# A change to a kernel

A Trainium2 kernel in raw Bass. Each change is traced through the code before it is run; then its result is given, and at the end why.

## The inputs

From the reference program:

~~~python
D_MODEL = 1024
BATCH = 1
SEQ = 512
DEPTH = 1
DEC_BATCH = 8
DEC_SEQ = 8
PAST_LEN = 4096
PAGE_SIZE = 128
MIX_WIDTH = D_MODEL
SGU_WIDTH = MIX_WIDTH // 2
CONV_WIDTH = MIX_WIDTH - SGU_WIDTH
SGU_HEADS = 4
SGU_HEAD_DIM = SGU_WIDTH // SGU_HEADS
CHUNK = 128
CONV_K = 31
MEM_TOKENS = 256
X_HEADS = 4
X_HEAD_DIM = D_MODEL // X_HEADS
FFN_DIM = 4 * D_MODEL
IN_COLS = 2 * SGU_WIDTH + 2 * CONV_WIDTH
EPS = 1e-6
kernel_name = 'hymba_sgu_conformer_macaron_decoder_step'
_drawn_inputs = setup_inputs
def setup_inputs(seed: int = 0) -> dict:
    key = jax.random.key(seed)
    ks = iter(jax.random.split(key, 48))
    def nrm(shape, scale):
        return jax.random.normal(next(ks), shape, jnp.float32) * scale
    def gain(shape):
        return 1.0 + nrm(shape, 0.02)
    L = DEPTH
    d = D_MODEL
    return {
        'x_prompt': nrm((BATCH, SEQ, d), 1.0),
        'x_sample': nrm((DEC_BATCH, DEC_SEQ, d), 1.0),
        'mem_prompt': nrm((BATCH, MEM_TOKENS, d), 1.0),
        'cache_mem_k': nrm((L, DEC_BATCH, MEM_TOKENS, X_HEADS, X_HEAD_DIM), 1.0),
        'cache_mem_v': nrm((L, DEC_BATCH, MEM_TOKENS, X_HEADS, X_HEAD_DIM), 1.0),
        'state_conv': nrm((L, DEC_BATCH, CONV_K - 1, CONV_WIDTH), 0.5),
        'ffn1_g_pre': gain((L, d)),
        'ffn1_w_gate': nrm((L, d, FFN_DIM), d ** -0.5),
        'ffn1_w_up': nrm((L, d, FFN_DIM), d ** -0.5),
        'ffn1_w_down': nrm((L, FFN_DIM, d), FFN_DIM ** -0.5),
        'ffn1_g_post': gain((L, d)),
        'mix_g_pre': gain((L, d)),
        'mix_w_in': nrm((L, d, IN_COLS), d ** -0.5),
        'sgu_ln_g': gain((L, SGU_WIDTH)),
        'sgu_ln_b': nrm((L, SGU_WIDTH), 0.02),
        'sgu_w_s': nrm((L, SGU_HEADS, CHUNK, CHUNK), CHUNK ** -0.5),
        'sgu_b_s': 1.0 + nrm((L, SGU_HEADS, CHUNK), 0.02),
        'conv_w': nrm((L, CONV_K, CONV_WIDTH), CONV_K ** -0.5),
        'conv_b': nrm((L, CONV_WIDTH), 0.02),
        'conv_ln_g': gain((L, CONV_WIDTH)),
        'conv_ln_b': nrm((L, CONV_WIDTH), 0.02),
        'mix_w_out': nrm((L, MIX_WIDTH, d), MIX_WIDTH ** -0.5),
        'mix_g_post': gain((L, d)),
        'mem_g': gain((L, d)),
        'xattn_g_pre': gain((L, d)),
        'xattn_w_q': nrm((L, d, X_HEADS * X_HEAD_DIM), d ** -0.5),
        'xattn_w_k': nrm((L, d, X_HEADS * X_HEAD_DIM), d ** -0.5),
        'xattn_w_v': nrm((L, d, X_HEADS * X_HEAD_DIM), d ** -0.5),
        'xattn_w_o': nrm((L, X_HEADS * X_HEAD_DIM, d), (X_HEADS * X_HEAD_DIM) ** -0.5),
        'xattn_g_post': gain((L, d)),
        'ffn2_g_pre': gain((L, d)),
        'ffn2_w_gate': nrm((L, d, FFN_DIM), d ** -0.5),
        'ffn2_w_up': nrm((L, d, FFN_DIM), d ** -0.5),
        'ffn2_w_down': nrm((L, FFN_DIM, d), FFN_DIM ** -0.5),
        'ffn2_g_post': gain((L, d)),
    }
def setup_inputs(seed=0):
    import zlib
    import numpy as np
    out = dict(_drawn_inputs(seed))
    spreads = {}
    factors = {'ffn1_g_pre': 3.885,
     'ffn1_g_post': 5.909,
     'sgu_ln_g': 8.091,
     'sgu_ln_b': 8.57,
     'sgu_b_s': 4.702,
     'conv_b': 4.197,
     'conv_ln_g': 7.084,
     'conv_ln_b': 8.0,
     'mix_g_post': 4.064,
     'mem_g': 2.911,
     'xattn_g_pre': 4.992,
     'xattn_g_post': 18.973,
     'ffn2_g_pre': 28.985,
     'ffn2_g_post': 47.087}
    for name, (base, spread) in spreads.items():
        noise = np.random.default_rng([zlib.crc32(name.encode()), seed]).standard_normal(out[name].shape)
        drawn = base * np.exp(spread * noise) if base else spread * noise
        out[name] = __import__('jax').numpy.asarray(drawn.astype(out[name].dtype))
    for name, factor in factors.items():
        out[name] = (out[name] * factor).astype(out[name].dtype)
    return out
~~~

## The kernel

This version passes the check below. Parts that the changes do not touch are left out, as marked.

~~~python
from contextlib import ExitStack
import concourse.bass as bass
from concourse import mybir
F32 = mybir.dt.float32
F32R = mybir.dt.float32r
ACT = mybir.ActivationFunctionType
ALU = mybir.AluOpType
AX_X = mybir.AxisListType.X
ds = bass.ds
PARTS = 2
PDT = F32R
PRODUCTS = [(0, 0), (0, 1), (1, 0)]
# ... lines 13 to 28 left out
CT = CW // P
TAPS = 31
LEFT = TAPS - 1
GLU_S = LEFT + SEQ
GLU_W = GLU_S + NB * (LEFT + DEC)
EPS = 1e-6
TT = 5
JOBS_PER_BLOCK = 3 * KT
SLABS_PER_BLOCK = JOBS_PER_BLOCK // 2
GROUPS = 8
KH = KT // 2
RAW = 2
P1, P5, P6, P2, P7, P4, P3 = range(7)
def token_tile(i):
    return i * P, (P if i < 4 else NB * DEC)
class Plan:
    def __init__(self):
        self.n = 0
        self.jobs = 0
        self.aux = {}
        self.base = {}
    def job_run(self, name, count):
        self.base[name] = (self.jobs, self.n)
        self.jobs += count
        self.n += count
    def use(self, *names):
        for name in names:
            self.aux[name] = (len(self.aux), self.n)
# ... lines 57 to 63 stand in the diff
    pl.use("state0", "state1", "mem0", "mem1")
    pl.job_run("glu1", 4)
    pl.use("rcol")
    pl.job_run("k0", 2)
    pl.job_run("sv0", 1)
    pl.job_run("sv1", 1)
    pl.use("vt0")
    pl.job_run("k2", 2)
    pl.job_run("sv2", 1)
    pl.use("vt1")
    pl.job_run("sv3", 1)
    pl.use("vt2")
    pl.job_run("u0", 1)
    pl.use("vt3")
    pl.job_run("u1", 1)
    pl.job_run("u2", 1)
    pl.job_run("u3", 1)
    pl.job_run("k4", 4)
    pl.job_run("v0", 4)
    pl.use("cmean", "sg0", "sg1", "cvar", "sg2", "sg3")
    pl.job_run("v4", 4)
    pl.use("ktok0", "ktok1")
    pl.job_run("out", 8)
    pl.use("vtok0", "post2", "vtok1", "glup", "glus", "pre3")
    pl.job_run("q", 8)
    for i in range(4):
        pl.use(f"sc{i}")
        for b in (2 * i, 2 * i + 1):
            pl.use(f"kta{b}", f"ktb{b}")
            if b:
                pl.use(f"ss{b - 1}")
        if i:
            pl.use(f"pt{i - 1}")
    pl.use("pt3", "ss7", "pv0", "pv1", "pv2", "sprob", *[f"pv{o}" for o in range(3, 8)], "pvs", "pvt")
    pl.job_run("o", 8)
    pl.use("post3", "pre4")
    pl.job_run("ffn2", BLOCKS * JOBS_PER_BLOCK)
    pl.use("yh0", "post4", "yf0")
    for i in range(1, TT):
        pl.use(f"yh{i}", f"yf{i}")
    return pl
def build(nc, a, out):
    pl = make_plan()
# ... lines 107 to 115 left out
    with ctx:
# ... lines 117 to 138 left out
        gvec = sb("gvec", [P, 84])
        convw = sb("convw", [P, CT, TAPS + 1])
# ... lines 141 to 154 left out
        rr = views("region_r", [("R", [P, T], F32), ("acc", [P, T], F32)], [("part", [P, 4, HALF], F32)])
# ... lines 156 to 162 left out
        R, acc, part = (rr[k] for k in ("R", "acc", "part"))
# ... lines 164 to 181 left out
        rf = views("region_f", [("f", [P, KT, T], F32)],
                   [("ps", [P, MT, 2, HEADS, 4 * 40], F32)],
                   [("wsr", [P, 4, P], F32), ("graw", [84, P], F32), ("cwraw", [TAPS, CW], F32)])
# ... lines 185 to 190 left out
        f, ps, wsr, graw, cwraw = (rf[k] for k in ("f", "ps", "wsr", "graw", "cwraw"))
# ... lines 192 to 202 left out
        part1, part7 = part[:, 0], part[:, 1]
        part6 = (part[:, 2], part[:, 3])
# ... lines 205 to 210 left out
        gain = {name: [gvec[:, 8 * i + t:8 * i + t + 1] for t in range(KT)] for i, name in enumerate(GAINS)}
        CV0 = 8 * len(GAINS)
        convb, clg, clb = ([gvec[:, CV0 + 4 * i + t:CV0 + 4 * i + t + 1] for t in range(CT)] for i in range(3))
# ... lines 214 to 244 left out
        filled = sem("filled")
        loaded = [sem(f"loaded{i}") for i in range(RAW)]
        whi, wlo = sem("whi"), sem("wlo")
        ld_small, ld_cw, ld_ws, ld_bs, ld_ln, ld_st = (sem(f"ld_{x}") for x in ("small", "cw", "ws", "bs", "ln", "st"))
        ld_rest = sem("ld_rest")
# ... lines 250 to 268 left out
        for s, parts in (("pre", ("squared", "recip", "summed", "hi", "ready")),
                         ("post", ("squared", "recip", "added", "scaled", "done"))):
# ... lines 271 to 275 left out
        NORMS = ("pre1", "post1", "pre2", "cvar", "post2", "pre3", "post3", "pre4", "post4")
        rooted, spread = sem("rooted"), sem("spread")
        PER_NORM = {"squared": KT, "recip": 1, "summed": KT - 1, "hi": KT, "ready": KT, "scaled": KT, "done": KT}
        def normed_to(s, x, count):
            if s[0] != "p":
                return sums[s][x], count
            each = KT - 2 if x == "added" else PER_NORM[x]
            return sums[s][x], (int(s[-1]) - 1) * each + count
# ... lines 284 to 299 left out
        def aux(name):
            return slot(pl.aux[name][1])
# ... lines 302 to 305 left out
        def sample_out(part, g):
            return mid[:, part, :, SEQ + 32 * g:SEQ + 32 * (g + 1)].rearrange("p (h d) t -> p d h t", d=2)
# ... lines 308 to 315 left out
        def wait_aux(eng, name):
            eng.wait_ge(filled, pl.aux[name][0] + 1)
# ... lines 318 to 322 left out
        def wait_freed(eng, name):
            wait_use_freed(eng, pl.aux[name][1])
        def free(ins, u):
            ins.then_inc(slot_free[u % 4], 1)
        def free_aux(ins, name):
            free(ins, pl.aux[name][1])
# ... lines 329 to 383 left out
        def _(sp):
            def load_slab(s, src, b=0):
                if s >= RAW:
                    before = 2 * (s - RAW)
                    if is_kv(before):
                        sp.wait_ge(job_done, before + 2)
                    else:
                        sp.wait_ge(wlo, prepared(before) + 2 + b * KT)
                sp.dma_start(raw[:, s % RAW], src).then_inc(loaded[s % RAW], 16)
            def load_after_group(s, src, name, g, b):
                sp.wait_ge(q4_lo, group_count(name, g, b))
                sp.dma_start(raw[:, s % RAW], src).then_inc(loaded[s % RAW], 16)
# ... lines 396 to 399 left out
            def load_ffn(name):
# ... lines 401 to 406 left out
                def down_slabs(b):
                    for i in range(4):
                        src = down[:, ds(b, 1), :, 256 * i:256 * i + 256].rearrange("p o t c -> p (o t) c")
                        if i < RAW:
                            load_after_group(s0 + 8 + i, src, name, GROUPS - RAW + i, b)
                        else:
                            load_slab(s0 + 8 + i, src, b)
                for g in range(4 + RAW):
                    load_slab(s0 + g, gate_up(0, g))
                for g in range(4 + RAW, GROUPS):
                    load_after_group(s0 + g, gate_up(0, g), name, g - RAW, 0)
                down_slabs(0)
                with sp.Fori(1, BLOCKS) as b:
                    for g in range(RAW):
                        sp.wait_ge(wlo, prepared(2 * (s0 + 10 + g)) + 2 - KT + b * KT)
                        sp.dma_start(raw[:, (s0 + g) % RAW], gate_up(b, g)).then_inc(loaded[(s0 + g) % RAW], 16)
                    for g in range(RAW, GROUPS):
                        load_after_group(s0 + g, gate_up(b, g), name, g - RAW, b)
                    down_slabs(b)
                if name == "ffn1":
                    sp.wait_ge(job_done, pl.base[name][0] + BLOCKS * JOBS_PER_BLOCK - KT + 1)
                    sp.dma_start(memraw[:, :, :], a["mem_prompt"].rearrange("b (t p) d -> p (b t) d", p=P))\
                        .then_inc(ld_mem, 16)
            for i in range(4):
# ... lines 431 to 437 stand in the diff
            sp.dma_start(values[6], cv[6].rearrange("(t p) d -> p t d", p=P)).then_inc(values_in[6][0], 16)
            sp.wait_ge(wlo, prepared(2 * o_slab) + 2)
            sp.dma_start(values[7], cv[7].rearrange("(t p) d -> p t d", p=P)).then_inc(values_in[7][0], 16)
            sp.wait_ge(vs_used, 7)
            sp.dma_start(raw[:, (o_slab + 1) % RAW], static_slab(o_slab + 1)).then_inc(loaded[(o_slab + 1) % RAW], 16)
            wait_aux(sp, "pvs")
            sp.dma_start(raw[:, (o_slab + 2) % RAW], static_slab(o_slab + 2)).then_inc(loaded[(o_slab + 2) % RAW], 16)
            load_slab(o_slab + 3, static_slab(o_slab + 3))
            load_ffn("ffn2")
            for i in range(4):
                wait_freed(sp, f"yf{i}")
                sp.dma_start(y_prompt[0, i * P:(i + 1) * P, :], ytok[:, i]).then_inc(y_stored, 16)
            wait_freed(sp, "yf4")
            sp.dma_start(y_sample.rearrange("b s d -> (b s) d"), ytok[0:NB * DEC, 4]).then_inc(y_stored, 16)
            sp.wait_ge(y_stored, 16 * TT)
            sp.wait_ge(stored, 16 * 5)
            sp.wait_ge(k_stored, 16)
            sp.wait_ge(v_stored, 16)
        @block.gpsimd
        def _(pool):
            nc.gpsimd.memset(epst[:, 1:2], 4.0 * EPS).then_inc(eps_set, 1)
            nc.gpsimd.memset(epst[:, 2:3], EPS * (D // HEADS)).then_inc(eps_set, 1)
            nc.gpsimd.memset(epst[:, 0:1], EPS).then_inc(eps_set, 1)
            nc.gpsimd.memset(ident[:, :], 0.0).then_inc(id_set, 1)
# ... lines 462 to 465 left out
            for row, rows, src in VECTORS[6:]:
                pool.dma_start(graw[row:row + rows, :], src).then_inc(ld_rest, 16)
# ... lines 468 to 470 left out
            wait_freed(pool, "spatial")
# ... lines 472 to 513 left out
            for b in (1, 2, 3, 0, 4, 5, 6, 7):
                if b == 0:
                    pool.wait_ge(job_done, pl.base["q"][0] + 5)
                elif b < 4:
# ... lines 518 to 522 left out
            for b in (0, 1, 5, 2, 3, 4):
                if b < 3:
                    wait_aux(pool, f"ktb{4 + b}")
                elif b == 5:
# ... lines 527 to 534 left out
        def _(act):
            def prepare(J, b=0, products=None):
                if isinstance(b, int):
                    J, b = J + JOBS_PER_BLOCK * b, 0
                if is_kv(J) or J >= pl.jobs:
                    return
                s = J // 2
                act.wait_ge(loaded[s % RAW], 16 * (s // RAW + 1) + b * 16 * SLABS_PER_BLOCK // RAW)
                if products:
                    act.wait_ge(*products)
                elif last_user(J) is not None:
                    act.wait_ge(job_done, last_user(J) + 1 + b * JOBS_PER_BLOCK)
                nc.scalar.activation(weights(J)[:, 0], raw[:, s % RAW, :, (J % 2) * P:(J % 2 + 1) * P], ACT.Copy)\
                    .then_inc(whi, 1)
            def copy_job(name, i, dst, cols=None):
# ... lines 550 to 552 left out
                elif name == "v4" and i >= 2:
# ... lines 554 to 557 left out
            def square(name, t, src):
                if t >= 2:
                    act.wait_ge(*normed_to(name, "added", max(t - 2, 1)))
                nc.scalar.activation(sq[:, t % 2] if src.ndim == 2 else halves(sq[:, t % 2]), src, ACT.Square)\
                    .then_inc(sums[name]["squared"], 1)
            def root(name, n_features, kind="plain", beside=None):
                k, col = ROOTS[kind]
                wait_aux(act, name)
                nc.scalar.activation(folded[:, :], aux(name)[:, 0, 0:FOLD], ACT.Sqrt, scale=k / n_features,
                                     bias=epst[:, col:col + 1]).then_inc(rooted, 1)
                if beside:
                    beside()
                if name != "cvar":
                    root_spread(name)
            def root_spread(name):
                act.wait_ge(spread, NORMS.index(name) + 1)
                if name.startswith("post"):
                    act.wait_ge(*normed_to(name, "scaled", 1))
                elif name in ("pre1", "pre4"):
                    act.wait_ge(normed, 1 if name == "pre1" else KT + 1)
                nc.scalar.activation(R[:, 0:HALF], spread_of(name, 0), ACT.Copy)
                free_aux(nc.scalar.activation(R[:, HALF:T], spread_of(name, 1), ACT.Copy), name)
            def warm(func):
                i = warmed[0] = warmed[0] + 1
                nc.scalar.activation(small[:, 90 + i:91 + i], epst[:, 0:1], func)
            warmed = [0]
            def pre_norm(post, pre, g, job, kind="plain", dst=n, ahead=None):
# ... lines 585 to 593 stand in the diff
                if ahead:
                    ahead()
                root(pre, D, kind, lambda: prepare(pl.base[job][0] + 3))
                prepare(pl.base[job][0] + 4)
            def gates(name, i, func, ahead=False):
                J, u = pl.base[name][0] + i, pl.base[name][1] + i
                for e in range(2):
                    if not ahead:
                        prepare(J + e + 2)
                    wait_use_freed(act, u + e)
                    nc.scalar.activation(sil[:, e], sil[:, e], func).then_inc(gate_out, 1)
            def ffn(name, post, beside=None):
                J0, u0 = pl.base[name]
                def b_high(dst, src):
                    nc.scalar.activation(dst, src, ACT.Copy).then_inc(b_hi, 1)
                def high(tile, src):
                    nc.scalar.activation(mid[:, 0, tile], src, ACT.Copy).then_inc(mid_hi, 1)
                def first_pair():
                    act.wait_ge(normed, KT * STAGE[name] + KH)
                    b_high(nb[:, P2, 0], B21)
                    b_high(nb[:, P3, 0], B22)
                    act.wait_ge(normed, KT * (STAGE[name] + 1))
                    b_high(nb[:, P1, 0], B11)
                    b_high(b12[:, 0], B12)
                    gates(name, 0, ACT.Silu, True)
                    prepare(J0 + 5)
                    prepare(J0 + 6)
                    for e in range(2):
                        wait_use_freed(act, u0 + 2 + e)
                        act.wait_ge(job_done, J0 + 4)
                        high(e, sil[:, e])
# ... lines 625 to 678 left out
                def high_first(g, b):
                    act.wait_ge(c11_mul, pair_count(name, g, b))
                    high(g - 1, up_c[:, 0])
                def high_second(g, b):
                    act.wait_ge(c22_mul, pair_count(name, g, b))
                    high(g, up_c[:, 1])
# ... lines 685 to 708 left out
                def groups(g0, b):
                    for g in range(g0, GROUPS):
# ... lines 711 to 716 left out
                        elif after_up:
# ... lines 718 to 749 left out
                def third_tile():
                    wait_use_freed(act, u0 + 6)
                    high(2, sil[:, 0])
                def fourth_tile():
                    wait_use_freed(act, u0 + 7)
                    high(3, sil[:, 1])
# ... lines 756 to 761 left out
                    groups(0, b)
                    down(b)
                groups(0, BLOCKS - 1)
                behind = J0 + BLOCKS * JOBS_PER_BLOCK
                for i in range(KT):
                    if 0 < i < KT - 1:
                        prepare(J0 + 16 + i + 2, BLOCKS - 1)
                    wait_use_freed(act, u0 + (BLOCKS - 1) * JOBS_PER_BLOCK + 16 + i)
                    square(post, i, f[:, i])
                    if name == "ffn2" and i < KT - 1:
                        nc.scalar.activation(f[:, i], f[:, i], ACT.Copy, scale=gain["ffn2_g_post"][i]).then_inc(y_gained, 1)
                    if i == 0:
                        warm(ACT.Sqrt)
                    if i == KT - 2:
                        prepare(behind + 1)
                    if beside and i == 4:
                        beside()
                if name == "ffn1":
                    root(post, D, "half", lambda: prepare(behind + 2))
            act.wait_ge(eps_set, 3)
            warm(ACT.Copy)
            for row, rows, src in VECTORS[:6]:
                act.dma_start(graw[row:row + rows, :], src).then_inc(ld_small, 16)
            for i in range(TT):
                o, m = token_tile(i)
# ... lines 787 to 795 stand in the diff
            def small_inputs():
                wait_aux(act, "convw")
                free_aux(nc.scalar.activation(convw[:, :, 0:TAPS], eight(aux("convw"))[:, 0:CT, 0:TAPS], ACT.Copy), "convw")
                wait_aux(act, "spatial")
                free_aux(nc.scalar.activation(wsT[:, :, :], eight(aux("spatial"))[:, 0:4, :], ACT.Copy), "spatial")
                warm(ACT.Sqrt)
            pre_norm(None, "pre1", "ffn1_g_pre", "ffn1", dst=mid, ahead=small_inputs)
            def memory_roots():
                act.wait_ge(ld_mem, 16)
                for t in range(MT):
                    if t:
                        act.wait_ge(mem_sq, t)
                    nc.scalar.activation(memjunk, memraw[:, t], ACT.Square, accum_out=mss[:, t:t + 1]).then_inc(mem_sq, 1)
                act.wait_ge(mem_sq, MT)
                nc.scalar.activation(mss, mss, ACT.Sqrt, scale=1.0 / D, bias=epst[:, 0:1]).then_inc(mem_rt, 1)
            ffn("ffn1", "post1", memory_roots)
            pre_norm("post1", "pre2", "mix_g_pre", "glu0")
            gates("glu0", 0, ACT.Sigmoid, True)
            prepare(pl.base["glu0"][0] + 5)
            for r in range(2):
                wait_aux(act, f"state{r}")
                if r == 0:
                    act.wait_ge(glu_zero, 1)
                for ct in range(CT):
                    dst = glu[:, ct, GLU_S + 38 * 4 * r:GLU_S + 38 * 4 * (r + 1)].rearrange("p (b k) -> p b k", b=4)[:, :, 0:LEFT]
                    src = aux(f"state{r}")[:, 0, ct * P:ct * P + 120].rearrange("p (b k) -> p b k", b=4)
                    ins = nc.scalar.activation(dst, src, ACT.Copy)
                free_aux(ins, f"state{r}")
            for t in range(MT):
                wait_aux(act, f"mem{t}")
                for kt in range(KT):
                    ins = nc.scalar.activation(memT[:, kt, t * P:(t + 1) * P], eight(aux(f"mem{t}"))[:, kt, :], ACT.Copy,
                                               scale=gain["mem_g"][kt])
                free_aux(ins, f"mem{t}")
            def scale_windows(ct, first, last):
# ... lines 831 to 837 left out
                for k in range(first, last):
                    ins = nc.scalar.activation(tap_of(ct, k), sample_window(ct, k), ACT.Copy, scale=convw[:, ct, k:k + 1])
# ... lines 840 to 850 left out
            free_aux(nc.scalar.activation(rc[0:NB * DEC, 4:5], aux("rcol")[0:NB * DEC, 1, 0:1], ACT.Copy), "rcol")
            def v_turned(t):
# ... lines 853 to 859 left out
                free_aux(ins, f"vt{t}")
# ... lines 861 to 889 left out
            for t in range(CT):
# ... lines 891 to 894 left out
                if t >= 2:
                    act.wait_ge(*normed_to("cvar", "summed", t - 1))
# ... lines 897 to 913 left out
            def rows_turned(name, rows):
                for t in range(MT):
                    wait_aux(act, f"{name}{t}")
                    free_aux(nc.scalar.activation(rows[:, t], flat(aux(f"{name}{t}")), ACT.Copy), f"{name}{t}")
            rows_turned("ktok", ktok)
            def project(job, post, beside=None):
                behind = pl.base[job][0] + KT
                for t in range(KT):
# ... lines 922 to 925 left out
                    square(post, t, slot(u)[:, :, 0:HALF])
# ... lines 927 to 937 left out
                root(post, D, beside=before_spread)
            def rows_of_mix():
                rows_turned("vtok", vtok)
                wait_aux(act, "glup")
                free_aux(nc.scalar.activation(osm[64:64 + LEFT, :], aux("glup")[0:LEFT, 0, :], ACT.Copy), "glup")
                wait_aux(act, "glus")
                free_aux(nc.scalar.activation(osm[0:NB * DEC, :], aux("glus")[0:NB * DEC, 0, :], ACT.Copy), "glus")
# ... lines 945 to 955 left out
            def keys_turned(b):
                wait_aux(act, f"kta{b}")
                free_aux(nc.scalar.activation(kts[:, b % 2, :, 0:P], eight(aux(f"kta{b}")), ACT.Copy), f"kta{b}")
            def probs_turned(i):
                wait_aux(act, f"pt{i}")
                free_aux(nc.scalar.activation(pT[:, :, i * P:(i + 1) * P], eight(aux(f"pt{i}")), ACT.Copy), f"pt{i}")
            for i in range(4):
# ... lines 963 to 969 left out
                free_aux(ins, f"sc{i}")
# ... lines 971 to 994 left out
            free_aux(ins, "sprob")
# ... lines 996 to 1009 left out
            free_aux(nc.scalar.activation(vrs[0:64, 4:5], aux("post4")[0:64, 0, 4:5], ACT.Sqrt, scale=k / D,
                                          bias=epst[0:64, col:col + 1]), "post4")
            for i in range(TT):
                m = token_tile(i)[1]
                wait_aux(act, f"yh{i}")
                free_aux(nc.scalar.activation(ytok[0:m, i], flat(aux(f"yh{i}"))[0:m, :], ACT.Copy), f"yh{i}")
        @block.vector
        def _(dve):
            V = nc.vector
            def prepare(J, b=0):
                if isinstance(b, int):
                    J, b = J + JOBS_PER_BLOCK * b, 0
                if is_kv(J) or J >= pl.jobs:
                    return
                s = J // 2
                dve.wait_ge(whi, prepared(J) + 1 + b * KT)
                V.tensor_tensor(weights(J)[:, 1], raw[:, s % RAW, :, (J % 2) * P:(J % 2 + 1) * P],
                                weights(J)[:, 0].bitcast(F32), ALU.subtract).then_inc(wlo, 1)
            def add_square(name, t):
                if t == 0 or t == KT - 1:
                    return
                dve.wait_ge(*normed_to(name, "squared", t + 1))
                if t > 1:
                    dve.wait_ge(*normed_to(name, "added", t - 1))
# ... lines 1034 to 1038 left out
            def low_part(pre, g, t, dst=n):
                dve.wait_ge(*normed_to(pre, "hi", t + 1))
                V.scalar_tensor_tensor(out=dst[:, 1, t], in0=h[:, t], scalar=gain[g][t], in1=dst[:, 0, t].bitcast(F32),
                                       op0=ALU.mult, op1=ALU.subtract).then_inc(sums[pre]["ready"], 1)
            def post_norm(post, g, pre=None, gpre=None, dst=n, behind=None):
                reciprocal(post)
                if behind:
                    prepare(pl.base[behind][0] + 2)
                dve.wait_ge(spread, NORMS.index(post) + 1)
                def scaled(t):
                    dst, by = (f[:, t], R[:, :]) if t else (halves(f[:, t]), spread_over(post))
                    V.scalar_tensor_tensor(out=dst, in0=dst, scalar=gain[g][t], in1=by,
                                           op0=ALU.mult, op1=ALU.mult).then_inc(sums[post]["scaled"], 1)
                def added(t):
                    dve.wait_ge(*normed_to(post, "scaled", t + 1))
                    V.tensor_tensor(h[:, t], h[:, t], f[:, t], ALU.add).then_inc(sums[post]["done"], 1)
                def low(t):
                    if pre:
                        low_part(pre, gpre, t, dst)
                scaled(0)
                added(0)
                wait_freed(dve, post)
# ... lines 1061 to 1071 left out
            def pre_sum(pre, job):
                reciprocal(pre)
                prepare(pl.base[job][0] + 3)
                if pre in ("pre1", "pre4"):
                    dve.wait_ge(spread, NORMS.index(pre) + 1)
                else:
                    wait_freed(dve, pre)
# ... lines 1079 to 1084 left out
            def ffn(name, post, g_pre, beside=None):
# ... lines 1086 to 1095 left out
                def first_pair():
                    if name == "ffn1":
                        for aux_name in ("gains", "convw", "spatial"):
                            wait_freed(dve, aux_name)
                    pre = "pre1" if name == "ffn1" else "pre4"
                    V.scalar_tensor_tensor(out=halves(f[:, 0]), in0=halves(h[:, 0]), scalar=gain[g_pre][0], in1=spread_over(pre),
                                           op0=ALU.mult, op1=ALU.mult).then_inc(normed, 1)
                    wait_freed(dve, pre)
# ... lines 1104 to 1303 left out
                for i in range(KT):
# ... lines 1305 to 1307 left out
                    add_square(post, i)
# ... lines 1309 to 1312 left out
            for i in (1, 3):
                o, m = token_tile(i)
                wait_aux(dve, f"x{i}")
                free_aux(V.tensor_copy(h[:, :, o:o + m], eight(aux(f"x{i}"))[:, :, 0:m]), f"x{i}")
            for i in range(TT):
                wait_freed(dve, f"x{i}")
            wait_freed(dve, "gains")
            for t in range(KT):
                low_part("pre1", "ffn1_g_pre", t, mid)
                if t in (0, 2, 4):
                    prepare(t // 2)
            pre_sum("pre1", "ffn1")
# ... lines 1325 to 1354 left out
            def conv(pair, beside):
                for e in range(2):
                    wait_use_freed(dve, pl.base[f"glu{pair}"][1] + 2 + e)
                for k in range(TAPS):
# ... lines 1359 to 1361 left out
                    for e in range(2):
                        ct = 2 * pair + e
                        w = convw[:, ct, k:k + 1]
# ... lines 1365 to 1396 left out
            wait_freed(dve, "convw")
# ... lines 1398 to 1427 left out
            for t in range(CT):
                ins = V.scalar_tensor_tensor(out=halves(f[:, 4 + t]), in0=aux("cmean")[:, :, 0:HALF], scalar=-1.0 / CW,
# ... lines 1430 to 1432 left out
                else:
                    free_aux(ins, "cmean")
# ... lines 1435 to 1438 left out
            for t in range(4):
# ... lines 1440 to 1445 left out
                free_aux(V.tensor_tensor(s[:, SEQ:T].rearrange("p (b i) -> p b i", b=NB),
# ... lines 1447 to 1464 left out
            def project(job, post):
                for t in range(KT):
                    if t < KT - 1:
                        prepare(pl.base[job][0] + t + 2)
                    add_square(post, t)
# ... lines 1470 to 1479 left out
            def keys_turned(b):
                wait_aux(dve, f"ktb{b}")
                free_aux(V.tensor_copy(kts[:, b % 2, :, P:2 * P], eight(aux(f"ktb{b}"))), f"ktb{b}")
            def sample_scores(b):
                wait_aux(dve, f"ss{b}")
                got, sums_of = aux(f"ss{b}")[:, 0, 0:MEM], psm[:, b // 4]
                if b % 4 == 0:
                    free_aux(V.tensor_copy(sums_of, got), f"ss{b}")
                else:
                    wait_freed(dve, f"ss{b - 1}")
                    free_aux(V.tensor_tensor(sums_of, got, sums_of, ALU.add), f"ss{b}")
# ... lines 1491 to 1520 left out
            for o in range(KT):
                dve.wait_ge(mid_hi, HI0["att"] + o + 1)
                free_aux(V.tensor_tensor(mid[:, 1, o, 0:SEQ], aux(f"pv{o}")[:, 0, :], mid[:, 0, o, 0:SEQ].bitcast(F32),
                                         ALU.subtract), f"pv{o}")
            wait_aux(dve, "pvs")
            free_aux(V.tensor_copy(os_[:, 1], aux("pvs")[:, 1, 0:MEM]), "pvs")
            dve.wait_ge(mid_hi, HI0["att"] + KT + 1)
            for g in range(2):
                ins = V.tensor_tensor(sample_out(1, g), turned_out(g), sample_out(0, g).bitcast(F32), ALU.subtract)
            free_aux(ins, "pvt")
            project("o", "post3")
            post_norm("post3", "xattn_g_post", "pre4", "ffn2_g_pre", mid, "ffn2")
            pre_sum("pre4", "ffn2")
            ffn("ffn2", "post4", "ffn2_g_pre")
            last = pl.base["ffn2"][1] + BLOCKS * JOBS_PER_BLOCK - 1
            wait_use_freed(dve, last)
            V.tensor_scalar(sil[:, 0], f[:, KT - 1], gain["ffn2_g_post"][KT - 1], None, ALU.mult).then_inc(y_gained, 1)
            wait_freed(dve, "post4")
            V.reciprocal(rc[:, 0:4], vrs[:, 0:4])
            V.reciprocal(rc[0:64, 4:5], vrs[0:64, 4:5]).then_inc(y_recip, 1)
            dve.wait_ge(y_recip, 1)
            for i in range(TT):
                m = token_tile(i)[1]
                wait_aux(dve, f"yf{i}")
                wait_freed(dve, f"yh{i}")
                free_aux(V.scalar_tensor_tensor(out=ytok[0:m, i], in0=flat(aux(f"yf{i}"))[0:m, :], scalar=rc[0:m, i:i + 1],
# ... lines 1547 to 1554 stand in the diff
                if kt == KT - 1:
                    ins.then_inc(job_done, 1)
            def start_job(name, i, b=0):
                J, u = pl.base[name][0] + i, pl.base[name][1] + i
                wait_slot(pe, u, 6 * b)
                pe.wait_ge(wlo, prepared(J) + 1 + b * KT)
                return J, u
            def job(name, i, X, need=None, b=0):
                J, u = start_job(name, i, b)
                for kt in range(KT):
                    if need:
                        need(kt)
                    job_products(J, u, X, kt)
            def memory_jobs(name, count):
                for i in range(count):
                    J, u = pl.base[name][0] + i, pl.base[name][1] + i
                    s = J // 2
                    wait_slot(pe, u)
                    pe.wait_ge(loaded[s % RAW], 16 * (s // RAW + 1))
                    for kt in range(KT):
                        ins = pe.matmul(slot(u)[:, 0, 0:MEM], raw[:, s % RAW, kt, (J % 2) * P:(J % 2 + 1) * P], memT[:, kt, :],
                                        start=kt == 0, stop=kt == KT - 1)
                    ins.then_inc(job_done, 1)
            def half_of(tile):
                return lambda part, kt, half: tile[:, part, kt, half * HALF:(half + 1) * HALF]
            def jobs(name, X, need=None, count=KT, **kw):
                for i in range(count):
                    job(name, i, X, need if i == 0 else None, **kw)
            def turn(name, tiles):
                wait_slot(pe, pl.aux[name][1])
                for dst, src in tiles:
                    m = src.shape[0]
                    ins = pe.transpose(dst, src, ident[0:m, 0:m])
                ins.then_inc(filled, 1)
# ... lines 1589 to 1593 left out
            def spread_out(name):
                pe.wait_ge(*normed_to(name, "recip", 1))
# ... lines 1596 to 1603 left out
                    for half in range(2):
                        ins = pe.matmul(aux(name)[:, half, 0:HALF], ones[:, :], src[:, half * HALF:(half + 1) * HALF],
                                        start=t == 0, stop=t == count - 1)
                else:
                    ins = fold_in(name, src, t == 0, t == count - 1)
                if t < count - 1:
                    ins.then_inc(sums[name]["summed"], 1)
                else:
                    ins.then_inc(filled, 1)
            def sum_squares(name, first=None, second=None):
                wait_slot(pe, pl.aux[name][1])
                pe.wait_ge(*normed_to(name, "added", KT - 2))
                fold_in(name, acc, True, False)
                if first:
                    first()
                pe.wait_ge(*normed_to(name, "squared", KT))
                fold_in(name, sq[:, (KT - 1) % 2], False, True).then_inc(filled, 1)
                if second:
                    second()
                spread_out(name)
            ABREAST = ([((0, 0), (1, 0), (2, 0)), ((0, 1), (1, 1)), ((0, 2), (2, 1))]
                       + [((0, t), (1, t - 1)) for t in range(3, KT - 1)] + [((0, KT - 1),)],
                       [(1, KT - 2), (1, KT - 1)] + [(2, t) for t in range(2, KT)])
            LONG = ([((0, 0), (1, 0), (2, 0)), ((0, 1), (1, 1)), ((0, 2), (1, 2))] + [((0, t),) for t in range(3, KT)],
                    [(1, t) for t in range(3, KT)] + [(2, t) for t in range(1, KT)])
# ... lines 1629 to 1647 stand in the diff
                    part(i, t)
                spread_out(pre)
                for i, t in left[3:]:
                    part(i, t)
                for i in range(3, count):
                    job(name, i, half_of(src))
            def ffn(name, pre):
                J0, u0 = pl.base[name]
                def operand(xi, kt, half):
                    k = kt % KH
                    if kt >= KH:
                        return b12[:, xi, k] if half else nb[:, P1, xi, k]
                    return nb[:, P3, xi, k] if half else nb[:, P2, xi, k]
                def product(p, dst, start, marks):
                    for kt in range(KH):
                        for k, (wi, xi) in enumerate(PRODUCTS):
                            ins = pe.matmul(dst[:, 0:HALF], wu[:, p, wi, kt], nb[:, p, xi, kt],
                                            start=start and kt == 0 and k == 0,
                                            stop=kt == KH - 1 and k == len(PRODUCTS) - 1,
                                            skip_group_check=not start)
                            if kt == KH - 1 and k >= len(PRODUCTS) - len(marks):
                                ins.then_inc(marks[k - len(PRODUCTS)], 1)
                def x_bank(g):
                    return slot(group_use(name, g))[:, 0]
# ... lines 1672 to 1709 left out
                def block_of(g0, b):
                    def down_part(J, u, tiles):
                        for kt in tiles:
                            pe.wait_ge(mid_ready, MID0[name] + kt + 1 + b * KT)
                            job_products(J, u, half_of(mid), kt)
# ... lines 1715 to 1729 left out
                    first = start_job(name, 16, b)
                    down_part(*first, range(0, 4))
                    p4(g, b)
                    down_part(*first, range(4, 6))
                    p3(g, b)
                    second = start_job(name, 17, b)
                    down_part(*second, range(0, 6))
                    down_part(*first, range(6, 8))
                    down_part(*second, range(6, 8))
                    for i in range(2, KT):
                        job(name, 16 + i, half_of(mid), b=b)
                jobs_normed(name, pre, 4, mid, ALONE if name == "ffn1" else LONG)
                def operand_ready(kt):
                    if kt in (0, KH):
                        pe.wait_ge(b_lo, 8 * STAGE[name] + (4 if kt else 2))
                for i in range(4, 8):
                    job(name, i, operand, operand_ready if i == 4 else None)
                pe.wait_ge(b_lo, 8 * STAGE[name] + 8)
                block_of(4, 0)
                for b in range(1, BLOCKS):
                    block_of(0, b)
            pe.wait_ge(id_set, 2)
            pe.wait_ge(const_set, 1)
            for i in range(TT):
# ... lines 1754 to 1763 stand in the diff
            turn("spatial", [(eight(aux("spatial"))[:, hd, :], wsr[:, hd, :]) for hd in range(4)])
            ffn("ffn1", "pre1")
            sum_squares("post1")
            jobs_normed("glu0", "pre2", 4)
            pe.wait_ge(ld_st, 16)
            for r in range(2):
                turn(f"state{r}", [(eight(aux(f"state{r}"))[:, ct, 0:120], straw[:, r, ct * P:(ct + 1) * P]) for ct in range(CT)])
            for t in range(MT):
                pe.wait_ge(mem_n, t + 1)
                turn(f"mem{t}", [(eight(aux(f"mem{t}"))[:, kt, :], memraw[:, t, kt * P:(kt + 1) * P]) for kt in range(KT)])
            jobs("glu1", half_of(n), None, 4)
            pieces = []
            for i in range(TT):
                o, m = token_tile(i)
                pieces.append((flat(aux("rcol"))[0:m, i * P:(i + 1) * P], R[:, o:o + m]))
            wait_freed(pe, "pre2")
            turn("rcol", pieces)
            wait_freed(pe, "mem0")
            wait_freed(pe, "mem1")
            memory_jobs("k0", 2)
            def turn_v(t):
                wait_use_freed(pe, pl.base[f"sv{t}"][1])
                pieces = []
                for i in range(TT):
                    o, m = token_tile(i)
                    pieces.append((flat(aux(f"vt{t}"))[0:m, i * P:(i + 1) * P], sq[:, t % 2, o:o + m]))
                turn(f"vt{t}", pieces)
            jobs("sv0", half_of(n), None, 1)
            for t in range(1, 4):
                jobs(f"sv{t}", half_of(n), None, 1)
# ... lines 1794 to 1796 left out
            jobs("u0", half_of(n), None, 1)
            turn_v(3)
            for t in range(1, 4):
                jobs(f"u{t}", half_of(n), None, 1)
            memory_jobs("k4", 4)
            def spatial(heads):
# ... lines 1803 to 1817 left out
            spatial((0, 1))
            for t in range(CT):
                pe.wait_ge(*normed_to("cvar", "squared", t + 1))
                sum_tile("cvar", t, CT, sq[:, t % 2])
            spatial((2, 3))
            spread_out("cvar")
            memory_jobs("v4", 4)
            def turn_row(name, src, t):
                turn(f"{name}{t}", [(eight(aux(f"{name}{t}"))[:, ft, :], src[:, ft, t * P:(t + 1) * P]) for ft in range(KT)])
            for t in range(MT):
                turn_row("ktok", kT, t)
            jobs("out", half_of(mid), lambda kt: pe.wait_ge(mid_ready, MID0["mix"] + kt + 1))
# ... lines 1830 to 1834 left out
            def other_rows():
# ... lines 1836 to 1838 left out
                turn("glup", [(aux("glup")[0:LEFT, 0, ct * P:(ct + 1) * P], glu[:, ct, SEQ:SEQ + LEFT]) for ct in range(CT)])
                pe.wait_ge(gs_ready, 1)
                turn("glus", [(aux("glus")[0:NB * DEC, 0, ct * P:(ct + 1) * P], gsm[:, ct, :]) for ct in range(CT)])
# ... lines 1842 to 1857 left out
            def turn_probs(i):
                pe.wait_ge(p_ready, 4 * i + 4)
                turn(f"pt{i}", [(eight(aux(f"pt{i}"))[:, 2 * hd + t, :], prob[:, i % 2, hd, t * P:(t + 1) * P])
                                for hd in range(HEADS) for t in range(MT)])
            for i in range(4):
# ... lines 1863 to 1869 left out
                for b in (2 * i, 2 * i + 1):
                    pe.wait_ge(ld_k[b % 4], 16 * (b // 4 + 1))
                    keys = kring[:, b % 4] if b % 4 < 3 else k3[:, :, :]
                    for t, x in enumerate("ab"):
                        turn(f"kt{x}{b}", [(eight(aux(f"kt{x}{b}"))[:, ft, :], keys[:, t, ft * P:(ft + 1) * P]) for ft in range(KT)])
# ... lines 1875 to 1891 left out
            turn("sprob", [(aux("sprob")[:, t, r * P:(r + 1) * P], psm[:, r, t * P:(t + 1) * P]) for r in range(2) for t in range(MT)])
# ... lines 1893 to 1905 left out
            def turn_samples():
                pe.wait_ge(os_ready, 1)
                wait_freed(pe, "pvs")
                turn("pvt", [(aux("pvt")[:, 0, (2 * g + d) * P:(2 * g + d + 1) * P], os_[:, g, d * P:(d + 1) * P])
                             for g in range(2) for d in range(2)])
            J, u = start_job("o", 0)
            for half in range(2):
                for kt in range(KT):
                    if half == 0:
                        wait_freed(pe, f"pv{kt}")
                    elif kt == 0:
                        turn_samples()
                        wait_freed(pe, "pvt")
                    for k, (wi, xi) in enumerate(PRODUCTS):
                        ins = pe.matmul(slot(u)[:, half, 0:HALF], weights(J)[:, wi, kt], mid[:, xi, kt, half * HALF:(half + 1) * HALF],
                                        start=kt == 0 and k == 0, stop=kt == KT - 1 and k == len(PRODUCTS) - 1)
            ins.then_inc(job_done, 1)
            for i in range(1, KT):
                job("o", i, half_of(mid))
            sum_squares("post3")
            ffn("ffn2", "pre4")
            def rows_of_h(i):
                o, m = token_tile(i)
                turn(f"yh{i}", [(flat(aux(f"yh{i}"))[0:m, kt * P:(kt + 1) * P], h[:, kt, o:o + m]) for kt in range(KT)])
            def rows_of_f(i):
# ... lines 1931 to 1933 left out
                turn(f"yf{i}", [(flat(aux(f"yf{i}"))[0:m, kt * P:(kt + 1) * P], (f[:, kt] if kt < KT - 1 else sil[:, 0])[:, o:o + m])
                                for kt in range(KT)])
            def sum_rows():
                for i in range(TT):
                    o, m = token_tile(i)
                    for src in (acc, sq[:, (KT - 1) % 2]):
                        ins = pe.matmul(aux("post4")[0:m, 0, i:i + 1], src[:, o:o + m], ones[:, 0:1],
                                        start=src is acc, stop=src is not acc)
# ... lines 1942 to 1944 left out
            pe.wait_ge(*normed_to("post4", "added", KT - 2))
            pe.wait_ge(*normed_to("post4", "squared", KT))
# ... lines 1947 to 1975 left out
~~~

## The check

Each version is built for the chip and then run in the instruction-level simulator with its race detector on. The run must end, and the outputs must be finite and agree with the reference within bounds. A version can fail by a data race, a semaphore race, a deadlock, NaN or inf, wrong values, a read of memory that it has not written, or a refusal by the build. The simulator fills memory that was never written with NaN and refuses most reads of bytes that still belong to an earlier tile. The race detector takes semaphore waits and drains, with what follows from them, as order. Queue order serves between TensorE's matmuls and transposes, except in the row-tile case below; on another engine it does not order a compute instruction's write after an earlier compute instruction's read, whatever the distance. It also counts as data races, when nothing orders them, two engines on one PSUM bank and 32-partition quadrant, reads included; two matmuls from different row tiles of one tiling mode into one bank and quadrant; and two Pool instructions in which different Q7 cores both read or both write the same 16 partitions, the cores being counted from each operand's start partition. A wait on an engine's compute instruction covers its earlier compute instructions. Most reads of SBUF or PSUM bytes last written under another tensor's name are refused, padding included.

## Change 1, to the kernel above

~~~diff
--- before.py
+++ after.py
@@ -57,7 +57,7 @@
             self.n += 1
 def make_plan():
     pl = Plan()
-    pl.use("x0", "x1", "gains", "x2", "x3", "x4", "convw", "spatial", "pre1")
+    pl.use("x0", "x1", "x2", "x3", "x4", "gains", "convw", "spatial", "pre1")
     pl.job_run("ffn1", BLOCKS * JOBS_PER_BLOCK)
     pl.use("post1", "pre2")
     pl.job_run("glu0", 4)
@@ -431,7 +431,6 @@
                 sp.dma_start(xin[:, i], x_p[i * P:(i + 1) * P, :]).then_inc(ld_x[i], 16)
             sp.dma_start(xin[0:NB * DEC, 4], x_s).then_inc(ld_xs, 16)
             sp.dma_start(wsr[:, :, :], a["sgu_w_s"].rearrange("l h i j -> i (l h) j")).then_inc(ld_ws, 16)
-            sp.wait_ge(ld_small, 16 * 6)
             load_ffn("ffn1")
             load_static("glu0", 25)
             sp.wait_ge(wlo, prepared(2 * (o_slab - 1)) + 2)
@@ -585,9 +584,11 @@
                 for t in range(KT):
                     if post:
                         act.wait_ge(*normed_to(post, "done", t + 1))
-                    elif t in (1, 3, 5):
+                    elif t in (3, 5):
                         prepare(t // 2)
                     nc.scalar.activation(dst[:, 0, t], h[:, t], ACT.Copy, scale=gain[g][t]).then_inc(sums[pre]["hi"], 1)
+                    if t == 0 and not post:
+                        prepare(0)
                     if t >= 4:
                         act.wait_ge(*normed_to(pre, "summed", t - 3))
                     nc.scalar.activation(square_of(t), h[:, t], ACT.Square).then_inc(sums[pre]["squared"], 1)
@@ -787,9 +788,8 @@
                 if i % 2 == 0:
                     wait_aux(act, f"x{i}")
                     free_aux(nc.scalar.activation(h[:, :, o:o + m], eight(aux(f"x{i}"))[:, :, 0:m], ACT.Copy), f"x{i}")
-                if i == 1:
-                    wait_aux(act, "gains")
-                    free_aux(nc.scalar.activation(gvec[:, :], aux("gains")[:, 0, 0:84], ACT.Copy), "gains")
+            wait_aux(act, "gains")
+            free_aux(nc.scalar.activation(gvec[:, :], aux("gains")[:, 0, 0:84], ACT.Copy), "gains")
             for i in (1, 3):
                 wait_freed(act, f"x{i}")
             wait_freed(act, "x4")
@@ -1547,8 +1547,10 @@
                                                 in1=ytok[0:m, i], op0=ALU.mult, op1=ALU.add), f"yf{i}")
         @block.tensor
         def _(pe):
-            def job_products(J, u, X, kt):
+            def job_products(J, u, X, kt, high=None):
                 for k, (wi, xi) in enumerate(PRODUCTS):
+                    if high is not None and high == bool(xi):
+                        continue
                     for half in range(2):
                         ins = pe.matmul(slot(u)[:, half, 0:HALF], weights(J)[:, wi, kt], X(xi, kt, half),
                                         start=kt == 0 and k == 0, stop=kt == KT - 1 and k == len(PRODUCTS) - 1)
@@ -1629,19 +1631,23 @@
             ALONE = ([((0, t),) for t in range(KT)], [(i, t) for i in (1, 2) for t in range(KT)])
             def jobs_normed(name, pre, count, src=n, order=ABREAST):
                 J, u = pl.base[name]
-                def part(i, t):
-                    if t == 0:
+                def part(i, t, high=None):
+                    if t == 0 and high is not False:
                         wait_slot(pe, u + i)
                         pe.wait_ge(wlo, prepared(J + i) + 1)
-                    job_products(J + i, u + i, half_of(src), t)
+                    job_products(J + i, u + i, half_of(src), t, high)
                 wait_slot(pe, u)
-                for i in range(16):
+                for i in range(6 if pre == "pre1" else 16):
                     pe.matmul(slot(u)[:, 0, 0:P], ident[:, :], ident[:, :], start=True, stop=True)
                 along, left = order
                 for t in range(KT):
+                    if t == 0:
+                        pe.wait_ge(*normed_to(pre, "hi", 1))
+                        for i, tile in along[0]:
+                            part(i, tile, True)
                     pe.wait_ge(*normed_to(pre, "ready", t + 1))
                     for i, tile in along[t]:
-                        part(i, tile)
+                        part(i, tile, False if t == 0 else None)
                     pe.wait_ge(*normed_to(pre, "squared", t + 1))
                     sum_tile(pre, t, KT, square_of(t))
                 for i, t in left[:3]:
@@ -1754,10 +1760,9 @@
                 m = token_tile(i)[1]
                 pe.wait_ge(ld_x[i] if i < 4 else ld_xs, 16)
                 turn(f"x{i}", [(eight(aux(f"x{i}"))[:, kt, 0:m], xin[0:m, i, kt * P:(kt + 1) * P]) for kt in range(KT)])
-                if i == 1:
-                    pe.wait_ge(ld_small, 16 * 6)
-                    pe.wait_ge(ld_rest, 16 * 6)
-                    turn("gains", [(aux("gains")[:, 0, 0:84], graw[:, :])])
+            pe.wait_ge(ld_small, 16 * 6)
+            pe.wait_ge(ld_rest, 16 * 6)
+            turn("gains", [(aux("gains")[:, 0, 0:84], graw[:, :])])
             pe.wait_ge(ld_cw, 16)
             turn("convw", [(eight(aux("convw"))[:, ct, 0:TAPS], cwraw[:, ct * P:(ct + 1) * P]) for ct in range(CT)])
             pe.wait_ge(ld_ws, 16)
~~~

### Trace

1. The hunks, in order.
- `make_plan`: the first names become x0, x1, x2, x3, x4, gains, convw, spatial, pre1. PSUM slots (`u % 4`) and `filled` counts of gains and x2 to x4 move.
- SP: `sp.wait_ge(ld_small, 16 * 6)` goes, so the `raw` loads of ffn1 may start earlier.
- ACT `pre_norm`: `prepare(0)` moves from the front of t=1 to just after the hi write of t=0 (`whi`, `weights(0)`).
- ACT inputs: the copy into `gvec` moves from after i=1 to after the x4 copy.
- PE `job_products`: a `high` filter over PRODUCTS.
- PE `jobs_normed`: tile 0 split in two passes, a wait on "hi", and 6 warm-up matmuls for pre1.
- PE inputs: the gains turn moves after the x4 turn.

2. Plan numbers. New uses: x0=0, x1=1, x2=2, x3=3, x4=4, gains=5, convw=6, spatial=7, pre1=8. PE now issues x0..x4, gains, convw, spatial in that order, so `filled` reaches 6 at gains, and `wait_aux` asks for index 5 + 1 = 6. The lists agree. The total is unchanged, so later uses keep their slots.

3. Slots. x4 reuses slot 0 after x0 (freed by ACT), gains reuses slot 1 after x1 (freed by DVE), convw slot 2 after x2, spatial slot 3 after x3. Can ACT's free of gains meet a wait meant for x1's free? PE can fill gains only after `wait_slot` on slot 1, which needs the x1 free; ACT's increment is therefore second. No cycle: x1 and x3 are freed by DVE with only `wait_aux` in front. The bodies of `wait_slot` and `wait_use_freed` are left out; their names and the free in `slot_free[u % 4]` point to counts u//4 and u//4 + 1.

4. SP wait removed. Could the slab loads overwrite something the small loads feed? The loads write `raw`; the vectors go to `graw`, a view of region_f. SP's later `memraw` load waits `job_done`, which follows PE's gains turn and its own `ld_small` wait. The allocation of `raw` is left out, but no printed line ties it to `graw`.

5. `prepare(0)` moved. Old order on ACT: hi 0, square 0, prepare 0, hi 1. New: hi 0, prepare 0, square 0, hi 1. No wait stood between hi 0 and the old place, so no ordering is lost. It waits `loaded[0] >= 16`, which SP gives without needing ACT. DVE runs `low_part` 0, then `prepare(0)` waiting `whi` 1; then t=3 and t=5 give prepares 1 and 2, matching DVE's t=2 and t=4. DVE at t=2 waits for `whi` 2 while ACT at t=2 needs nothing from DVE; ACT's `summed` wait starts at t=4 (count 1), and PE's first sum needs ready 1 and `wlo` 1 only. For t=4 ACT has already done prepare 1 at t=3. No cycle.

6. The `gvec` copy. ACT's stream is now:
 copy x0 (frees slot 0, count 1), copy x2 (slot 2, count 1), copy x4 (slot 0, count 2), `wait_aux(act, "gains")`, `activation(gvec[:, :], aux("gains")...)` (frees slot 1, count 2), waits, then hi of t=0 with `scale=gain[g][t]`.
 `gain` entries are columns of `gvec`, so hi 0 reads as its per-partition scale what the directly preceding ACT instruction writes. What wait orders them?
 - `wait_freed(act, "x1")`: slot 1 at count 1, met by DVE's x1 free; gains' free is count 2.
 - `wait_freed(act, "x3")`: slot 3 at count 1, DVE's.
 - `wait_freed(act, "x4")`: slot 0 at count 2, the increment of ACT's x4 copy. A wait on it covers ACT instructions before x4's copy; the gains copy now comes after it.
 `small_inputs` follows this block directly and is only defined there. It is called through `ahead` after the whole tile loop. `pre_norm` opens with the loop, and with `post=None` the "done" wait is absent. So no wait reaches the gains copy.

7. Was it covered before? Old uses: gains=2, x2=3, x3=4, x4=5. ACT issued copy x0, gains, x2, x4, and waited for slot 1 at count 2, which was x4's own increment. That instruction was later than gains on the same engine, so the wait covered the `gvec` write. The change moves the write past the instruction whose completion carried it.

8. Does ACT's queue order suffice? The Trainium skill's page on VectorE reports that a ScalarE accumulator output used as the next op's `scale` operand is read stale without a semaphore, and says that the DRAIN after an op does not make a same-engine read-after-write safe. It lists an intervening op as a remedy for the measured DVE case, but here there is none: hi 0 is the next engine instruction, and sequencer waits already satisfied are not a completion signal for the copy. The kernel itself guards such pairs: `mem_sq` before `mss` is read on ACT, `y_recip` before `rc` is used on DVE. The check's detector counts waits and drains, not ACT queue order of this kind. This is an unordered write and read of `gvec`.

9. DVE's reads of `gvec`: `wait_freed(dve, "gains")` is slot 1 at count 2, ACT's gains free. These are ordered, so only ACT's own reads are exposed. Later hi reads follow PE waits only from t=4.

10. `high` filter. With `high=True` the skipped product is the one with xi=1, so (0,0) and (1,0) run; with `high=False` only (0,1) runs. Every product of tile 0 runs once. `start` sits on k=0, in the first pass, so bits are cleared before anything adds. For KT=8, `stop` and `job_done` belong to kt=7, untouched.

11. The "hi" wait. Pass one reads `dst[:, 0, 0]`, written by hi 0, and weights guarded by `wlo`. Could ABREAST's job 2 now block before ready 1? DVE's `prepare(behind + 2)` in `post_norm` precedes its low parts, and job 2's slot is the post norm's, freed by ACT's spread copies. Neither needs PE's tile 0. The 6 warm-up matmuls only shorten a filler and are overwritten by the `start` product in the same bank, PE against PE.

12. Gains turn on PE. It waits `ld_small` 96 and `ld_rest` 96 after x4's turn; both sets of DMAs are issued without waiting on PE in the printed lines. `graw` is read before `f` is written.

13. Weighing. Slots, counts, split products and the removed SP wait hold up. The pair from step 6, the `gvec` write followed at once by an ACT read as `scale`, has no wait on any schedule. It comes before the first ffn1 job. On a chip stale gains could follow, but in the check the race is met first. The forecast is a data race on `gvec` within ACT.

Verdict before the run: it fails with a data race (chance of passing: 6 in 100).

### Result

The version failed with a data race.

~~~text
RaceCondition: Single-core race (core 0)
READ(gvec) without proper synchronization with prior op WRITE(gvec) which is Activation instruction #11, but this READ is only synchronized with Activation instructions through #10.
Prior Instruction I-625 : ACT Activation wait:S[filled]>=6 out=[dt.float32@gvec_set:[[84, 128], [1, 84]]] in=[dt.float32@slot1_set:[[1024, 128], [1, 84]], 0, 1, 0] func=ActivationFunctionType.Copy  update:S[slot_free1]++1
Current Instruction I-629 : ACT Activation wait:S[slot_free0]>=2 out=[dt.float32r@mid_set:[[9216, 128], [1, 576]]] in=[dt.float32@h_set:[[4608, 128], [1, 576]], 0, dt.float32@gvec_set:[[84, 128], [1, 1]], 0] func=ActivationFunctionType.Copy  update:S[pre_hi]++1
~~~

## Trying a fix

Step 6 of the trace found this fault: I-625 is the moved `gvec` copy, ACT instruction #11, and I-629 is hi 0, whose `slot_free0` >= 2 reaches only the x4 copy, #10. The repair tried here supplies a wait for gains' own increment of `slot_free1`.

~~~diff
--- before.py
+++ after.py
@@ -794,4 +794,5 @@
                 wait_freed(act, f"x{i}")
             wait_freed(act, "x4")
+            wait_freed(act, "gains")
             def small_inputs():
                 wait_aux(act, "convw")
~~~

`wait_freed(act, "gains")` asks slot 1 for its second free, which is the increment of the `gvec` copy, so every later ACT read of a gain follows it. DVE already waits for that count. The next free of slot 1 belongs to the first ffn1 job, which PE starts only after the gains free, so no count can be stolen and no cycle arises. The remaining risk is a fault that this early race hid, in the split products or the dropped SP wait. Chance of passing: 88 in 100.

The patched version passed the check.

The pass confirms that a wait for the gains copy's own free orders `gvec` before hi 0; the patched version was not run on a chip. The patch cures the fault and keeps every hunk of the change. It gives up only the overlap of that copy with hi 0, which the data forbids. The wait for x4 is now covered by the new one and harmless. No run tested the `high` split or the removed SP wait alone.

## Why change 1 failed

The deciding rule is the check's: queue order on ACT does not order this read after the write, only waits and drains do, and a wait reaches no further than the instruction whose increment it counts. In the passing kernel the gains copy stood before the x2 and x4 copies, so the wait on x4 covered it. The Trainium skill's VectorE page reports a stale `scale` operand for a ScalarE accumulator output; for this plain copy harm on a chip is likely.

The trace in hindsight. The forecast of the trace was right. Step 6 decided it, by finding that the x4 wait covers only ACT work before the gains copy; step 7 named the old protection correctly. Step 11 is right for pre2: its job 2 comes four uses after post1 and takes that slot, which ACT's spread copies free. It is too general for pre3, where the plan puts vtok1, glup and glus between post2 and pre3, so that job 2 of q takes the slot of glus, which ACT's copy in `rows_of_mix` frees. Step 5 is false where it says that PE's first sum needs "ready 1 and `wlo` 1 only": `jobs_normed` also waits for `squared` 1 before `sum_tile`, and ACT gives that at t=0, so no cycle follows. Step 9 is false where it says that hi reads follow PE waits from t=4: in `pre_norm` the hi write of t=4 stands before that tile's `summed` wait, so the first hi read behind a PE wait is that of t=5. The verdict rests on hi 0 and does not change. The patched version clears the "hi" wait in the simulator. Step 3 leaned on the left-out wait bodies, step 4 on the left-out allocation of `raw`; `wait:S[slot_free0]>=2` supports the count assumed for x4, and the pass of the patched version bears out the rest for the simulator only.

To carry over. When a write is moved later on an engine, list the waits that used to cover it through a later instruction's increment, and check that a wait that still covers it, or a drain, lies between it and the same engine's first read, for instance a read as a `scale` operand.
